# A change to a kernel

A Trainium2 kernel in Tile for eight cores. Each change is traced through the code before it is run; then its result is given, and at the end why.

## The inputs

From the reference program:

~~~python
D_MODEL = 1024
BATCH = 1
SEQ = 512
DEPTH = 1
GRID_W = 64
HEAD_DIM = 64
A_HEADS = D_MODEL // (2 * HEAD_DIM)
A_KV_HEADS = A_HEADS // 4
A_WINDOW = 128
A_BLOCK = 128
B_HEADS = D_MODEL // (2 * HEAD_DIM)
B_KH_MAX = 8
B_KW = 16
D_FF = 4 * D_MODEL
EPS = 1e-6
A_WIDTH = A_HEADS * HEAD_DIM
A_KV_WIDTH = A_KV_HEADS * HEAD_DIM
B_WIDTH = B_HEADS * HEAD_DIM
IN_WIDTH = A_WIDTH + 2 * A_KV_WIDTH + 3 * B_WIDTH + 2 * D_MODEL
DEPTH_2 = 2
N_HEADS = D_MODEL // 128
QK_NOPE_DIM = 64
QK_ROPE_DIM = 32
QK_HEAD_DIM = QK_NOPE_DIM + QK_ROPE_DIM
V_HEAD_DIM = 64
ATTN_WIDTH = N_HEADS * V_HEAD_DIM
Q_LORA_RANK = D_MODEL // 4
KV_LORA_RANK = D_MODEL // 4
ROPE_THETA = 10000.0
Q_BLOCK = 128
FOURIER_WIDTH = D_MODEL // 2
FOURIER_GROUP_DIM = 128
N_FOURIER_GROUPS = FOURIER_WIDTH // FOURIER_GROUP_DIM
N_BRANCHES = 2
NORM_EPS = 1e-6
IN_WIDTH_2 = (Q_LORA_RANK + KV_LORA_RANK + QK_ROPE_DIM + ATTN_WIDTH
            + 2 * FOURIER_WIDTH + N_BRANCHES * D_MODEL)
def setup_float32(seed=0):
    out = dict(first_inputs(seed))
    for name, value in second_inputs(seed + 1).items():
        if name != "x":
            out[name + "_2"] = value
    return out
def setup_float32(seed=0):
    import zlib
    import numpy as np
    out = dict(_drawn_inputs(seed))
    spreads = {}
    factors = {'norm_mix': 8.0,
     'b_gate': 8.0,
     'sink': 8.0,
     'rpb': 6.852,
     'norm_mlp': 3.139,
     'norm_final': 2.822,
     'norm_g_2': 4.31,
     'q_latent_g_2': 8.0,
     'kv_latent_g_2': 8.0,
     'w_uq_2': 3.374,
     'q_head_g_2': 8.0,
     'k_head_g_2': 8.0,
     'b_merge_2': 8.0}
    for name, (base, spread) in spreads.items():
        noise = np.random.default_rng([zlib.crc32(name.encode()), seed]).standard_normal(out[name].shape)
        drawn = base * np.exp(spread * noise) if base else spread * noise
        out[name] = __import__('jax').numpy.asarray(drawn.astype(out[name].dtype))
    for name, factor in factors.items():
        out[name] = (out[name] * factor).astype(out[name].dtype)
    return out
def setup_inputs():
    return {k: jnp.asarray(v).astype(jnp.bfloat16) for k, v in setup_float32(0).items()}
~~~

## The kernel

This version passes the check below. Parts that the changes do not touch are left out, as marked.

~~~python
import contextlib
import numpy as np
import ml_dtypes
import concourse.bass as bass
import concourse.tile as tile
from concourse import mybir
BF = mybir.dt.bfloat16
F32 = mybir.dt.float32
F32R = mybir.dt.float32r
F16 = mybir.dt.float16
ACT = mybir.ActivationFunctionType
AL = mybir.AluOpType
X = mybir.AxisListType.X
AX = ("core_a", "core_b", "hbm")
ALL = [list(range(8))]
EPS = 1e-6
NEG = -1e30
def input_shard_spec():
    return {
        "sink": (None, AX),
        "rpb": (None, AX, None, None),
        "w_up": (None, None, AX),
        "w_down": (None, AX, None),
    }
# ... lines 25 to 84 left out
DBG = None
def kernel(tc, ins, outs):
    nc = tc.nc
    V, S, G, T = nc.vector, nc.scalar, nc.gpsimd, nc.tensor
    D = nc.sync
    pid = nc.sync.partition_id()
    tab = {k: nc.inline_tensor(v, name="tab_" + k) for k, v in _tables().items()}
    ET = mybir.EngineType
    DVE_, ACT_, PE_, POOL_ = ET.DVE, ET.Activation, ET.PE, ET.Pool
    SYNC = mybir.DependencyInfo(mybir.DependencyClass.Sync, mybir.DependencyReason.DATA)
    def dbg(name, ap):
        if DBG is not None and name in DBG:
            d = nc.dram_tensor("dbg_" + name, list(ap.shape), ap.dtype)
            D.dma_start(out=d[:], in_=ap)
    def after(inst, dep):
        tc.add_manual_dep(inst.ins, dep.ins.name, SYNC, reason="load paced behind the exchange")
    recent = []
    def paced(out, in_, gate=None, depth=3):
        i = D.dma_start(out=out, in_=in_)
        if gate is not None:
            after(i, gate)
        if len(recent) >= depth:
            after(i, recent[-depth])
        recent.append(i)
        return i
    es = contextlib.ExitStack()
    with es:
        cp = es.enter_context(tc.sbuf_pool(name="cst", bufs=1))
        wp = es.enter_context(tc.sbuf_pool(name="wts", bufs=1))
        dp = es.enter_context(tc.tile_pool(name="drm", bufs=1, space=bass.MemoryType.DRAM))
        pp = es.enter_context(tc.tile_pool(name="psm", bufs=8, space=bass.MemoryType.PSUM))
        n_ps = [0]
        def PS(shape, dt=F32):
            n_ps[0] += 1
            return pp.tile(shape, dt, name=f"ps{n_ps[0]}", tag="ps")
        mwx = contextlib.ExitStack()
        mw = mwx.enter_context(tc.sbuf_pool(name="mlpw", bufs=1, side="right"))
# ... lines 122 to 124 left out
        lp = l0.enter_context(tc.sbuf_pool(name="l0", bufs=1))
        atp = l0.enter_context(tc.sbuf_pool(name="att0", bufs=1))
        wm = cp.tile([128, 512], BF, name="wm")
        V.memset(wm[:], 0.0)
        def warm(ap, n, cols=512):
            for _ in range(n):
                T.matmul(ap, wm[:, 0:ap.shape[0]], wm[:, 0:cols], start=True, stop=True, skip_group_check=True)
        idb = cp.tile([128, 128], BF, name="idb")
        S.dma_start(out=idb[:], in_=tab["ident"][:, :])
        xt = lp.tile([128, 4, 1024], BF, name="xt", tag="xt")
        for i in range(4):
            D.dma_start(out=xt[:, i, :], in_=ins["x"][0, 128 * i:128 * i + 128, :])
        rowA = cp.tile([8, 128], BF, name="rowA")
        S.dma_start(out=rowA[:], in_=ins["norm_mix"][0].rearrange("(a p) -> a p", p=128))
        rrow = lp.tile([1, 640], BF, name="rrow")
        V.memset(rrow[:], 0.0)
        D.dma_start(out=rrow[0:1, 48:513], in_=ins["rpb"][0].rearrange("h a b -> h (a b)"))
        W = ins["w_in"][0].rearrange("(a p) f -> p a f", p=128)
        wqk = lp.tile([128, 8, 256], BF, name="wqk", tag="Wa")
# ... lines 144 to 146 left out
        rpd = dp.tile([640], BF, name="rpd")
        D.dma_start(out=rpd[:].unsqueeze(0), in_=rrow[:])
        biasA = lp.tile([128, 384], BF, name="biasA")
        D.dma_start(out=biasA[:], in_=tab["biasA"][bass.ds(pid, 1), :, :].rearrange("o p f -> p (o f)"))
        revJ = lp.tile([128, 128], BF, name="revJ")
        D.dma_start(out=revJ[:], in_=tab["revJ"][:, :])
        m8 = lp.tile([128, 2, 64], BF, name="m8")
        D.dma_start(out=m8[:], in_=tab["m8"][:, :, :])
        HHr = lp.tile([128, 14, 64], BF, name="HHr")
# ... lines 156 to 159 left out
        sk = lp.tile([128, 1], BF, name="sk")
        D.dma_start(out=sk[:], in_=ins["sink"][0, 0:1].partition_broadcast(128))
        wv = lp.tile([128, 8, 128], BF, name="wv")
        for dst, off in ((0, (pid // 4) * 64 + 640), (64, pid * 64 + 1792)):
            D.dma_start(out=wv[:, :, dst:dst + 64], in_=W[:, :, bass.ds(off, 64)])
        wg = lp.tile([128, 8, 256], BF, name="wg")
        for dst, off in ((0, pid * 128 + 2304), (128, pid * 128 + 3328)):
            D.dma_start(out=wg[:, :, dst:dst + 128], in_=W[:, :, bass.ds(off, 128)])
        xo = lp.tile([64, 1024], BF, name="xo")
        D.dma_start(out=xo[:], in_=ins["x"][0, bass.ds(pid * 64, 64), :])
        rowB = cp.tile([50, 128], BF, name="rowB")
        G.memset(rowB[:], 0.0)
        D.dma_start(out=rowB[40:42, :], in_=ins["b_gate"][0].rearrange("(b f) -> b f", b=2)[:, bass.ds(pid * 128, 128)])
        perm = lp.tile([128, 3, 128], BF, name="perm")
        D.dma_start(out=perm[:], in_=tab["perm"][:, :, :])
        def small_rows():
            D.dma_start(out=rowB[0:8, :], in_=ins["norm_mlp"][0].rearrange("(a p) -> a p", p=128))
            D.dma_start(out=rowB[8:16, :], in_=ins["norm_final"].rearrange("(a p) -> a p", p=128))
            D.dma_start(out=rowB[16:32, :], in_=ins["norm_g_2"].rearrange("l (a p) -> (l a) p", p=128))
            D.dma_start(out=rowB[32:36, :], in_=ins["q_latent_g_2"].rearrange("l (a p) -> (l a) p", p=128))
            D.dma_start(out=rowB[36:40, :], in_=ins["kv_latent_g_2"].rearrange("l (a p) -> (l a) p", p=128))
            D.dma_start(out=rowB[42:46, :], in_=ins["b_merge_2"].rearrange("l b f -> (l b) f")[:, bass.ds(pid * 128, 128)])
            D.dma_start(out=rowB[46:48, 0:96], in_=ins["q_head_g_2"][:, :])
            D.dma_start(out=rowB[48:50, 0:96], in_=ins["k_head_g_2"][:, :])
        small_rows()
        idf = cp.tile([128, 128], F32, name="idf")
        V.tensor_copy(idf[:], idb[:])
        onef = cp.tile([128, 128], F32, name="onef")
        G.memset(onef[:], 1.0)
        oneb = cp.tile([128, 2], BF, name="oneb")
        G.memset(oneb[:], 1.0)
        oner = cp.tile([128, 2], F32R, name="oner")
        V.tensor_copy(oner[:], onef[:, 0:2])
        mh = cp.tile([128, 8], F32, name="mh")
        G.memset(mh[:], -0.5)
        sel = cp.tile([128, 3, 64], F32, name="sel")
        G.memset(sel[:], 0.0)
        G.memset(sel[:, 1, :], 1.0)
        idh = cp.tile([128, 128], F16, name="idh")
        G.tensor_copy(idh[:], idb[:])
        def rsq(out, in_):
            sh = list(out.shape[1:])
            e = mh[0:out.shape[0], 0:int(np.prod(sh))]
            if len(sh) == 2:
                e = e.rearrange("p (a b) -> p a b", a=sh[0])
            return G.tensor_tensor(out, in_, e, op=AL.pow)
        def rows_to_cols(row, n, name):
            ps = PS([128, n], BF)
            T.transpose(ps[:], row[:], idb[0:n, 0:n])
            t = cp.tile([128, n], F32, name=name)
            V.tensor_copy(t[:], ps[:])
            return t
        xT = lp.tile([128, 8, 512], BF, name="xT")
        st = lp.tile([128, 8], F32, name="st")
        junk = lp.tile([128, 1024], BF, name="junk")
        pw = PS([128, 512])
        warm(pw[:], 5)
        for i in range(4):
            if i == 2:
                gmix = rows_to_cols(rowA, 8, "gmix")
            ps = PS([128, 8, 128], BF)
            for k in range(8):
                T.transpose(ps[:, k, :], xt[:, i, 128 * k:128 * k + 128], idb[:])
            V.tensor_copy(xT[:, :, 128 * i:128 * i + 128], ps[:])
            S.activation(junk[:], xt[:, i, :], ACT.Square, accum_out=st[:, i:i + 1])
        r0 = lp.tile([128, 4], F32, name="r0")
        dg = lp.tile([128, 4, 128], F32, name="dg")
        def fold(w, n, name, off=False, pool_lo=False):
            hi = lp.tile([128, 8, n], BF, name=name + "h", tag={"wg": "Wa"}.get(name, name + "h"))
            lo = lp.tile([128, 8, n], BF, name=name + "l", tag={"wg": "xt"}.get(name, name + "l"))
            def fhi(ks):
                for k in ks:
                    (G if off else V).tensor_scalar(hi[:, k, :], w[:, k, :], gmix[:, k:k + 1], None, op0=AL.mult)
            def flo(ks):
                for k in ks:
                    if pool_lo:
                        if k % 4 == 0:
                            wt = lp.tile([128, 2, n], F32, name="wt", tag="junk")
                        G.tensor_scalar(wt[:, k % 2], w[:, k, :], gmix[:, k:k + 1], None, op0=AL.mult)
                        G.tensor_tensor(lo[:, k, :], wt[:, k % 2], hi[:, k, :], op=AL.subtract)
                        continue
                    V.scalar_tensor_tensor(lo[:, k, :], w[:, k, :], gmix[:, k:k + 1], hi[:, k, :], op0=AL.mult, op1=AL.subtract)
            return (hi, lo), fhi, flo
        mvx = contextlib.ExitStack()
        mvx.enter_context(tc.manual_schedule(engines={DVE_, PE_, ACT_, POOL_}))
        wqkf, fhi, flo = fold(wqk, 256, "wqk")
        wvf, vhi, vlo = fold(wv, 128, "wv", True)
        fhi(range(4))
# ... lines 248 to 251 left out
        flo(range(2, 8))
        V.tensor_tensor(dg[:], idf[:].unsqueeze(1).broadcast_to([128, 4, 128]), r0[:].unsqueeze(2).broadcast_to([128, 4, 128]), op=AL.mult)
        q32 = atp.tile([128, 512], F32, name="q32")
        k32 = atp.tile([128, 512], F32, name="k32")
        qkp = [PS([128, 512]), PS([128, 512])]
        warm(qkp[0][:], 3)
        for kh in range(2):
            for a in range(2):
                for k in range(4 * kh, 4 * kh + 4):
                    T.matmul(qkp[a][:], wqkf[0][:, k, 128 * a:128 * a + 128], xT[:, k, :], start=k == 0, stop=False)
        for a in range(2):
            for k in range(8):
                T.matmul(qkp[a][:], wqkf[1][:, k, 128 * a:128 * a + 128], xT[:, k, :], start=False, stop=k == 7)
            if a == 0:
                ps = PS([128, 512])
                T.matmul(ps[:], onef[:], dg[:].rearrange("p a b -> p (a b)"), start=True, stop=True)
                rB = lp.tile([128, 512], F32, name="rB")
                S.copy(rB[:], ps[:])
        HH = lp.tile([128, 14, 64], BF, name="HH")
        V.tensor_tensor(HH[:], HHr[:], m8[:, 0, :].unsqueeze(1).broadcast_to([128, 14, 64]), op=AL.mult)
        V.tensor_tensor(HH[:], HH[:], m8[:, 1, :].unsqueeze(1).broadcast_to([128, 14, 64]), op=AL.add)
        skf = cp.tile([128, 2], F32, name="skf")
        V.tensor_copy(skf[:, 0:1], sk[:])
        V.tensor_scalar(skf[:, 1:2], sk[:], 8.0, None, op0=AL.mult)
        vhi(range(8))
        vlo(range(4))
        V.tensor_tensor(q32[:], qkp[0][:], rB[:], op=AL.mult)
        vlo(range(4, 6))
        V.tensor_tensor(k32[:], qkp[1][:], rB[:], op=AL.mult)
        vlo(range(6, 8))
        dbg("q32", q32[:])
        wab = {}
        wot = {}
        def load_ab(l, gate=None):
            a = ins["w_proj_a"][0] if l == 0 else ins["w_attn_proj_2"][l - 1]
            b = ins["w_proj_b"][0] if l == 0 else ins["w_fourier_proj_2"][l - 1]
            t = wp.tile([128, 8, 1024], BF, name=f"wab{l}", tag="wab")
            for s_, hf in ((a, 0), (b, 1)):
                r = s_.rearrange("(h d) f -> d h f", d=64)
                for j in range(2):
                    paced(t[64 * hf:64 * hf + 64, 4 * j:4 * j + 4, :], r[:, 4 * j:4 * j + 4, :], gate)
            wab[l] = t
        def load_out(l, gate=None):
            a = ins["w_out"][0] if l == 0 else ins["w_out_2"][l - 1]
            t = wp.tile([128, 8, 1024], BF, name=f"wout{l}", tag="wout")
            r = a.rearrange("(k p) f -> p k f", p=128)
            for j in range(4):
                paced(t[:, 2 * j:2 * j + 2, :], r[:, 2 * j:2 * j + 2, :], gate)
            wot[l] = t
        load_ab(0)
        wups = mw.tile([128, 8, 512], BF, name="wups")
        r_ = ins["w_up"][0].rearrange("(k p) f -> p k f", p=128)
        for j in range(2):
            paced(wups[:, 4 * j:4 * j + 4, :], r_[:, 4 * j:4 * j + 4, :])
        load_out(0)
        wdns = mw.tile([128, 4, 1024], BF, name="wdns")
# ... lines 308 to 310 left out
        wup = mw.tile([128, 8, 512], F32R, name="wup")
        wdn = mw.tile([128, 4, 1024], F32R, name="wdn")
        PA = atp.tile([128, 4, 384], F32, name="PA")
        PB = atp.tile([128, 4, 512], F32, name="PB")
        mx = atp.tile([128, 8], F32, name="mx")
        nb = atp.tile([128, 8], F32, name="nb")
        sm = atp.tile([128, 8], F32, name="sm")
        esk = atp.tile([128, 4], F32, name="esk")
        rc = atp.tile([128, 8], F32, name="rc")
        vr = atp.tile([128, 4, 2, 192], F32R, name="vr")
        G.tensor_copy(vr[:, :, :, 64:128], sel[:, 0, :].unsqueeze(1).unsqueeze(1).broadcast_to([128, 4, 2, 64]))
        kbs = [list(range(max(0, i - 1), min(4, i + 2))) for i in range(4)]
        def scores(i):
            n = 128 * len(kbs[i])
            k0 = 128 * kbs[i][0]
            off = k0 - 128 * (i - 1)
            pa = PS([128, 512])
            pb = PS([128, 512])
            qs = slice(128 * i, 128 * i + 128)
            T.matmul(pa[:, 0:n], q32[0:64, qs], k32[0:64, k0:k0 + n], start=True, stop=True)
            T.matmul(pb[:], q32[64:128, qs], k32[64:128, :], start=True, stop=False)
            T.matmul(pb[:], revJ[:], HH[:, 6 - 2 * i:14 - 2 * i, :], start=False, stop=True)
            V.tensor_tensor_reduce(out=PA[:, i, 0:n], in0=pa[:, 0:n], in1=biasA[:, off:off + n], scale=1.0, scalar=skf[:, 1:2],
                                   op0=AL.add, op1=AL.max, accum_out=mx[:, i:i + 1])
            V.tensor_scalar(nb[:, i:i + 1], mx[:, i:i + 1], -0.125, None, op0=AL.mult)
            V.reduce_max(mx[:, 4 + i:5 + i], pb[:], axis=X)
            V.tensor_scalar(nb[:, 4 + i:5 + i], mx[:, 4 + i:5 + i], -0.125, None, op0=AL.mult)
            S.activation(PA[:, i, 0:n], PA[:, i, 0:n], ACT.Exp, bias=nb[:, i:i + 1], scale=0.125, accum_out=sm[:, i:i + 1])
            S.activation(PB[:, i, :], pb[:], ACT.Exp, bias=nb[:, 4 + i:5 + i], scale=0.125, accum_out=sm[:, 4 + i:5 + i])
        vps = PS([128, 4, 128])
        def values(p, tiles):
            for i in tiles:
                for k in range(8):
                    T.matmul(vps[:, i, :], xT[:, k, 128 * i:128 * i + 128], wvf[p][:, k, :], start=p == 0 and i == 0 and k == 0,
                             stop=p == 1 and i == 3 and k == 7, skip_group_check=True)
        def values_out():
            for i in range(4):
                o = vr[:, i, 0, :].rearrange("p (a b) -> p a b", a=3)[:, 0:3:2, :]
                o2 = vr[:, i, 1, :].rearrange("p (a b) -> p a b", a=3)[:, 0:3:2, :]
                pv = vps[:, i, :].rearrange("p (a b) -> p a b", a=2)
                S.activation(o, pv, ACT.Copy, scale=r0[:, i:i + 1])
                V.scalar_tensor_tensor(o2, pv, r0[:, i:i + 1], o.bitcast(F32), op0=AL.mult, op1=AL.subtract)
        rsb = atp.tile([128, 2, 256], F32, name="rsb")
        y32 = atp.tile([128, 8, 64], F32, name="y32")
        ysd = l0t.tile([128, 8, 128], BF, name="ysd0")
        yrc = l0t.tile([128, 8, 128], BF, name="yrc0")
        kAs = [sorted(set(kbs[2 * p]) | set(kbs[2 * p + 1])) for p in range(2)]
        PTs, dgs = {}, {}
        def pair_t(p):
            i0, i1 = 2 * p, 2 * p + 1
            S.activation(esk[:, i0:i0 + 2], nb[:, i0:i0 + 2], ACT.Exp, bias=skf[:, 0:1])
            V.tensor_tensor(sm[:, i0:i0 + 2], sm[:, i0:i0 + 2], esk[:, i0:i0 + 2], op=AL.add)
            smv = sm[:].rearrange("p (a b) -> p a b", a=2)[:, :, i0:i0 + 2]
            rcv = rc[:].rearrange("p (a b) -> p a b", a=2)[:, :, i0:i0 + 2]
            V.reciprocal(rcv, smv)
            kA = kAs[p]
            dg2 = dgs[p] = atp.tile([128, 4, 128], F32, name="dg2", bufs=2)
            G.tensor_copy(rcp[:, p].rearrange("p (a b) -> p a b", a=2), rcv)
            G.tensor_tensor(dg2[:], idf[:].unsqueeze(1).broadcast_to([128, 4, 128]), rcp[:, p].unsqueeze(2).broadcast_to([128, 4, 128]), op=AL.mult)
            PT = PTs[p] = atp.tile([128, 7, 256], F32R, name="PT", bufs=2)
            for t0, kl, P_, isA in ((0, kA[:2], PA, True), (2, kA[2:], PA, True), (3, [0, 1], PB, False), (5, [2, 3], PB, False)):
                ps = PS([128, 2, 256])
                spans = []
                for n, kb in enumerate(kl):
                    for m, i in enumerate((i0, i1)):
                        if isA and kb not in kbs[i]:
                            continue
                        j = kbs[i].index(kb) if isA else kb
                        T.transpose(ps[:, n, 128 * m:128 * m + 128], P_[:, i, 128 * j:128 * j + 128], idf[:])
                        a = 256 * n + 128 * m
                        if spans and spans[-1][1] == a:
                            spans[-1][1] = a + 128
                        else:
                            spans.append([a, a + 128])
                for a, b in spans:
                    (V.tensor_copy if isA else S.copy)(PT[:, t0:t0 + len(kl)].rearrange("p a b -> p (a b)")[:, a:b],
                                                       ps[:].rearrange("p a b -> p (a b)")[:, a:b])
        def pair_v(p):
            i0, i1 = 2 * p, 2 * p + 1
            kA, PT, dg2 = kAs[p], PTs[p], dgs[p]
            yp_ = PS([128, 256])
            f = True
            for hl in range(2):
                full = [kb for kb in kA if kb in kbs[i0] and kb in kbs[i1]]
                part = [kb for kb in kA if kb not in full]
                for kb in full:
                    T.matmul(yp_[:], vr[:, kb, hl, 0:128], PT[:, kA.index(kb), :], start=f, stop=False, skip_group_check=True)
                    f = False
                for kb in part:
                    m = 0 if kb in kbs[i0] else 1
                    T.matmul(yp_[:, 128 * m:128 * m + 128], vr[:, kb, hl, 0:128], PT[:, kA.index(kb), 128 * m:128 * m + 128], start=False, stop=False, skip_group_check=True)
                for kb in range(4):
                    T.matmul(yp_[:], vr[:, kb, hl, 64:192], PT[:, 3 + kb, :], start=False, stop=hl == 1 and kb == 3, skip_group_check=True)
            ps = PS([128, 256])
            for a in range(2):
                T.matmul(ps[:], sel[:, 1 - a:3 - a, :].rearrange("p a b -> p (a b)"), dg2[:, 2 * a:2 * a + 2].rearrange("p a b -> p (a b)"), start=a == 0, stop=a == 1)
            S.copy(rsb[:, p], ps[:])
            ys = slice(4 * p, 4 * p + 4)
            V.tensor_tensor(y32[:, ys].rearrange("p a b -> p (a b)"), yp_[:], rsb[:, p], op=AL.mult)
            S.copy(ysd[:, ys, 0:64], y32[:, ys])
            V.tensor_tensor(ysd[:, ys, 64:128], y32[:, ys], ysd[:, ys, 0:64], op=AL.subtract)
        rcp = atp.tile([128, 2, 4], F32, name="rcp")
        wgf, ghi, glo = fold(wg, 256, "wg", True, True)
        ghi(range(8))
        values(0, (0, 1))
        scores(0)
        values(0, (2,))
        scores(1)
        values(0, (3,))
        glo(range(4))
        scores(2)
        values(1, (0, 1))
        scores(3)
        values(1, (2, 3))
# ... lines 425 to 427 left out
        glo(range(4, 8))
        for k in range(8):
            G.tensor_copy(wup[:, k, :], wups[:, k, :])
        vec = rows_to_cols(rowB, 50, "vec")
        hb = cp.tile([128, 6], F32, name="hb")
        V.tensor_scalar(hb[:], vec[:, 40:46], 0.5, None, op0=AL.mult)
        tsd = atp.tile([128, 2, 8, 64], F32, name="tsd")
        trc = l0t.tile([128, 2, 8, 64], F32, name="trc0")
        def gate0_mm(ps, g, p):
            for k in range(8):
                T.matmul(ps[:], wgf[p][:, k, 128 * g:128 * g + 128], xT[:, k, :], start=p == 0 and k == 0, stop=p == 1 and k == 7)
        def gate0(ps, g):
            gt = atp.tile([128, 512], F32, name="gt")
            V.tensor_tensor(gt[:], ps[:], rB[:], op=AL.mult)
            S.activation(tsd[:, g].rearrange("p a b -> p (a b)"), gt[:], ACT.Tanh, scale=0.5, bias=hb[:, g:g + 1])
        A2A = dict(rearrange="R p S f -> S p R f")
        AG = dict(repeat="R p f -> S p R f")
        pg = PS([128, 512])
        gate0_mm(pg, 0, 0)
        pair_v(0)
        pair_v(1)
        gate0_mm(pg, 0, 1)
        dbg("y32", y32[:])
        with tc.collective(replica_groups=ALL, shared_outs=[yrc[:], trc[:]], sems=3) as cc:
            inc = cc.remote_dma_broadcast_einops(yrc[:], ysd[:], remote_sem=cc.sems[0], **A2A)
            gate0(pg, 0)
            pg = PS([128, 512])
            vecb = cp.tile([128, 4], BF, name="vecb")
            V.tensor_copy(vecb[:], vec[:, 46:50])
            gq = cp.tile([128, 3, 2], F32, name="gq")
            ps = PS([128, 3, 2])
            for a in range(3):
                c = 0 if a == 0 else 2
                T.matmul(ps[:, a, :], perm[:, a, :], vecb[:, c:c + 2], start=True, stop=True)
            V.tensor_copy(gq[:], ps[:])
            xoT = l0t.tile([128, 8, 64], F32, name="xoT")
# ... lines 464 to 467 left out
            gate0_mm(pg, 1, 0)
            gate0_mm(pg, 1, 1)
            inc1 = cc.remote_dma_broadcast_einops(trc[:, 0], tsd[:, 0], remote_sem=cc.sems[1], **A2A)
            gate0(pg, 1)
            inc2 = cc.remote_dma_broadcast_einops(trc[:, 1], tsd[:, 1], remote_sem=cc.sems[2], **A2A)
            cc.wait_inc(cc.sems[0], inc, acquire=[yrc[:]])
            cc.wait_inc(cc.sems[1], inc1, acquire=[trc[:, 0]])
            cc.wait_inc(cc.sems[2], inc2, acquire=[trc[:, 1]])
        for k in range(4):
            for j in range(2):
                G.tensor_copy(wdn[:, k, 512 * j:512 * j + 512], wdns[:, k, 512 * j:512 * j + 512])
        mvx.close()
        l0.close()
        tp = es.enter_context(tc.sbuf_pool(name="tmp", bufs=1))
        def vb(c, n):
            return vec[:, c:c + n].unsqueeze(2).broadcast_to([128, n, 64])
        def proj(l, yr, npass, tga, tgb, w=0):
            md = []
            merged = None
            for hf in range(2):
                ya = PS([128, 4, 64])
                yb = PS([128, 4, 64])
                if hf == 0 and w:
                    warm(ya[:].rearrange("p a b -> p (a b)"), w, 256)
                    warm(yb[:].rearrange("p a b -> p (a b)"), w, 256)
# ... lines 493 to 502 left out
                ma = tp.tile([128, 4, 64], F32, name="ma", bufs=2)
                mb = tp.tile([128, 4, 64], F32, name="mb", bufs=2)
                mt = tp.tile([128, npass, 4, 64], BF if npass == 2 else F16, name=f"md{npass}", bufs=2)
# ... lines 506 to 508 left out
                if npass == 2:
                    V.tensor_tensor(ma[:], ma[:], mb[:], op=AL.add)
                    S.copy(mt[:, 0], ma[:])
                    V.tensor_tensor(mt[:, 1], ma[:], mt[:, 0], op=AL.subtract)
                else:
                    V.tensor_tensor(mt[:, 0], ma[:], mb[:], op=AL.add)
                md.append(mt)
            return md, merged
        def wout(l, md, npass):
# ... lines 518 to 520 left out
            for kh, mos in ((0, (0, 1)), (1, (0,)), (1, (1,))):
                for k in range(4):
                    for p in range(npass):
                        for mo in mos:
                            for mm in range(4):
                                m = 4 * mo + mm
                                T.matmul(po[mo][:, mm, :], wot[l][:, 4 * kh + k, 128 * m:128 * m + 128], md[kh][:, p, k, :],
                                         start=kh == 0 and k == 0 and p == 0 and mm == 0, stop=kh == 1 and k == 3 and p == npass - 1 and mm == 3,
                                         skip_group_check=True)
            return po
        W2 = {}
        def w2_early(l, wq, gate, prep=True):
            w = ins["w_in_2"][l].rearrange("(a p) f -> p a f", p=128)
            lat = wq.tile([128, 8, 544], BF, name=f"wlat{l}")
            for j in range(2):
                paced(lat[:, 4 * j:4 * j + 4, :], w[:, 4 * j:4 * j + 4, 0:544], gate)
            pe = wq.tile([128, 8, 128], BF, name=f"wpe{l}")
            uqs = wq.tile([128, 2, 8, 96], BF, name=f"uqs{l}")
            paced(uqs[:], ins["w_uq_2"][l].rearrange("(k p) (h f) -> p k h f", p=128, f=96), gate)
            uq = wq.tile([128, 2, 8, 128], BF, name=f"uq{l}")
            ukv = None
            if prep:
                ukv = wq.tile([128, 2, 1024], BF, name=f"ukv{l}")
# ... lines 544 to 549 left out
        def w2_prep(l, r):
            lat, pe, uq, ukv, uqs = r
            for d, s_ in ((0, 512), (16, 528), (32, 512), (48, 528), (64, 528), (80, 512), (96, 528), (112, 512)):
                G.tensor_copy(pe[:, :, d:d + 16], lat[:, :, s_:s_ + 16])
            for k in range(2):
                G.tensor_copy(uq[:, k, :, 0:96], uqs[:, k])
                G.tensor_copy(uq[:, k, :, 96:112], uqs[:, k, :, 80:96])
                G.tensor_copy(uq[:, k, :, 112:128], uqs[:, k, :, 64:80])
        def w2_col(l, wq, gate):
            w = ins["w_in_2"][l].rearrange("(a p) f -> p a f", p=128)
            col = wq.tile([128, 8, 512], BF, name=f"wcol{l}")
            for dst, off, n in ((128, (pid // 2) * 128 + 1056, 128), (0, pid * 64 + 544, 64), (64, pid * 64 + 1568, 64),
                                (256, pid * 128 + 2080, 128), (384, pid * 128 + 3104, 128)):
                paced(col[:, :, dst:dst + n], w[:, :, bass.ds(off, n)], gate)
            return (col,)
        cpl = es.enter_context(tc.sbuf_pool(name="c2", bufs=1))
        gfg = cpl.tile([128, 8], F32, name="gfg")
        V.tensor_tensor(gfg[:], vec[:, 8:16], vec[:, 16:24], op=AL.mult)
        def rope_load(l, pool, gate):
            t = pool.tile([128, 3, 512], F32, name=f"rope{l}")
            paced(t[:], tab["rope"][:, :, :], gate)
            return t
        md, merged0 = proj(0, yrc, 2, trc[:, 0], trc[:, 1])
        po = wout(0, md, 2)
        x1 = cp.tile([128, 8, 64], F32, name="x1")
        x2 = cp.tile([128, 8, 64], F32, name="x2")
        mlx = contextlib.ExitStack()
        mp = mlx.enter_context(tc.sbuf_pool(name="mlp", bufs=1))
        xs = mp.tile([128, 8, 64], F32R, name="xs")
        sq = mp.tile([128, 8, 64], BF, name="sq")
# ... lines 580 to 586 left out
        def tokbc(r, n, w=0):
            d = tp.tile([64, n, 64], F32, name=f"tokd{n}", bufs=2)
            V.tensor_tensor(d[:], idf[0:64, 0:64].unsqueeze(1).broadcast_to([64, n, 64]), r.unsqueeze(2).broadcast_to([64, n, 64]), op=AL.mult)
            ps = PS([128, n, 64])
            warm(ps[:].rearrange("p a b -> p (a b)"), w, 64 * n)
            T.matmul(ps[:], onef[0:64, :], d[:], start=True, stop=True)
            return ps
        xps = [(0, 1), (1, 2), (2, 4), (4, 6), (6, 8)]
        xe = [mp.tile([128, 8, b - a, 64], F32R, name=f"xe{j}", tag=f"xe{j}") for j, (a, b) in enumerate(xps)]
# ... lines 596 to 602 left out
        vv = tp.tile([64, 2], F32, name="vv")
        def token_var():
            ps = PS([64, 1])
            for k in range(8):
                T.matmul(ps[:], sq[:, k, :], oneb[:, 0:1], start=k == 0, stop=k == 7)
            V.tensor_scalar(vv[:, 0:1], ps[:], 1.0 / 1024, EPS, op0=AL.mult, op1=AL.add)
            V.tensor_scalar(vv[:, 1:2], vv[:, 0:1], vv[:, 0:1], EPS, op0=AL.mult, op1=AL.mult)
        def token_var2():
            vps = tokbc(vv[:, 0:1], 1)
            vB = mp.tile([128, 64], F32, name="vB")
            S.copy(vB[:], vps[:, 0, :])
            for j, (a, b) in enumerate(pieces):
                V.tensor_tensor(rvs[j][:, 8].rearrange("p (a b) -> p a b", b=64), x1[:, a:b], vB[:].unsqueeze(1).broadcast_to([128, b - a, 64]), op=AL.mult)
        rvs = [mp.tile([128, 9, 64 * (b - a)], F32, name=f"rv{a}") for j, (a, b) in enumerate(pieces)]
# ... lines 617 to 626 left out
        u = mp.tile([128, 4, 512], F32R, name="u")
        for m in range(4):
            ur = mp.tile([128, 512], F32, name="ur", bufs=2)
# ... lines 630 to 638 left out
        def layer_begin(l, first):
            s = L()
            s.l, s.first, s.np = l, first, 2 if l == 0 else 1
            s.n = 0
            s.sq = tp.tile([128, 2, 8, 64], BF, name="lsq0")
            s.ht = tp.tile([128, 8, 64], F32, name="lht")
            s.g = gfg if first else vec[:, 16 + 8 * l:24 + 8 * l]
            s.hs = tp.tile([128, s.np, 8, 64], BF if s.np == 2 else F16, name=f"lhs{s.np}")
            return s
        def feed_hi(s, x, a, b, fast=False):
# ... lines 649 to 659 left out
            E_ = V if fast else G
# ... lines 661 to 687 left out
        def down_mm(ms):
            for m in ms:
                pd[m] = PS([128, 512])
            for k in range(4):
                for m in ms:
                    i_ = T.matmul(pd[m][:], wdn[:, k, 128 * m:128 * m + 128], u[:, k, :], start=k == 0, stop=k == 3)
            return i_
        with tc.collective(replica_groups=ALL, shared_outs=[t[:, 0:8] for t in rvs], sems=5) as cc:
            incs = []
            sds = [mp.tile([128, 8, b - a, 64], F32, name=f"sd{j}", tag=f"xe{(j + 2) % 5}") for j, (a, b) in enumerate(pieces)]
            def stage(m, E_):
                j = [j for j, (a, b) in enumerate(pieces) if a <= m < b][0]
                a, b = pieces[j]
                E_(sds[j][:, :, m - a, :], pd[m][:].rearrange("p (a b) -> p a b", a=8))
                if m == b - 1:
                    incs.append(cc.remote_dma_broadcast_einops(rvs[j][:, 0:8], sds[j][:].rearrange("p a b c -> p a (b c)"), remote_sem=cc.sems[j], **A2A))
# ... lines 704 to 721 left out
            dft = w2p.tile([128, 2, 4, 512], F16, name="dft")
            cd = w2p.tile([128, 128], F16, name="cd")
            onr = w2p.tile([128, 128], F32R, name="onr")
# ... lines 725 to 728 left out
            uk1 = w2p.tile([128, 2, 1024], BF, name="ukv1")
            def reduce(j):
                a, b = pieces[j]
                if j == 3:
                    r = rvs[j]
                    for h in (4, 2, 1):
                        G.tensor_tensor(r[:, 0:h], r[:, 0:h], r[:, h:2 * h], op=AL.add)
                    return G.tensor_tensor(x2[:, a], r[:, 0], r[:, 8], op=AL.add)
                return V.tensor_reduce(out=x2[:, a:b].rearrange("p a b -> p (a b)"), in_=rvs[j][:].rearrange("p r f -> p f r"), op=AL.add, axis=X)
# ... lines 738 to 749 left out
        def layer(s, xin, on_k, mid, late):
            mls = contextlib.ExitStack()
            mls.enter_context(tc.manual_schedule(engines={DVE_, PE_, ACT_, POOL_}))
            r = layer_(s, xin, on_k, mid, late, mls)
            return r
        def layer_(s, xin, on_k, mid, late, mls):
            l, first, npass = s.l, s.first, s.np
            lat, pe, uq, ukv, col = W2[l]
            h16 = yp.tile([128, 8, 64], F16, name="h16", tag="h16")
            he = [yp.tile([128, 8, 256], F16, name=f"he{a}", tag=f"he{a}") for a in range(2)]
            kps = yp.tile([128, 64], F32, name="kps")
            kpr = yp.tile([128, 2, 8, 64], F32, name="kpr")
            qd = yp.tile([128, 8, 64], F32, name="qd", tag="E")
            qr = yp.tile([128, 8, 64], F32, name="qr")
            kd = yp.tile([128, 8, 64], F32, name="kd", tag="C")
            kr = yp.tile([128, 8, 64], F32, name="kr")
            xn = xin
            with tc.collective(replica_groups=ALL, shared_outs=[he[0][:], he[1][:], kpr[64:128], qr[:], kr[:]], sems=5) as cc:
                def heads(c):
                    ps = PS([128, 8, 64])
                    for p in range(npass):
                        for k in range(2):
                            for h in range(8):
                                wt = uq[:, k, h, :] if c == 0 else ukv[:, k, 128 * h:128 * h + 128]
                                T.matmul(ps[:, h, :], wt, ls[:, p, c + k, :], start=p == 0 and k == 0 and h == 0,
                                         stop=p == npass - 1 and k == 1 and h == 7, skip_group_check=True)
                    return ps
                lsq = yp.tile([128, 4, 64], F32R, name="lsq", tag="lsq")
                S.activation(lsq[:], s.pl[:, 0:4], ACT.Square)
                t = yp.tile([64, 2], F32, name="t")
                rt = yp.tile([64, 2], F32, name="rt")
                if first:
                    V.tensor_scalar(t[:, 1:2], s.st[:, 0:1], 1.0 / 1024, vv[:, 1:2], op0=AL.mult, op1=AL.add)
                    te = yp.tile([64, 1], F32, name="te")
# ... lines 784 to 788 left out
                le = yp.tile([64, 1], F32, name="le")
                V.tensor_scalar(le[:], t[:, 0:1], EPS, None, op0=AL.mult)
                lg = yp.tile([128, 4, 64], F32, name="lg", tag="lg")
                V.tensor_tensor(lg[:].rearrange("p (a b) c -> p a b c", a=2), s.pl[:, 0:4].rearrange("p (a b) c -> p a b c", a=2),
                                vec[:, 32:40].rearrange("p (a b) -> p a b", a=2)[:, :, 2 * l:2 * l + 2].unsqueeze(3).broadcast_to([128, 2, 2, 64]), op=AL.mult)
                ls = yp.tile([128, npass, 4, 64], BF if npass == 2 else F16, name=f"ls{npass}")
# ... lines 795 to 801 left out
                lt = yp.tile([64, 2], F32, name="lt")
                V.tensor_scalar(lt[:], ps[:, :, 0], 1.0 / 256, le[:], op0=AL.mult, op1=AL.add)
                lr = yp.tile([64, 2], F32, name="lr")
# ... lines 805 to 813 left out
                rkp = yp.tile([128, 64], F32, name="rkp")
                S.copy(rkp[:], rps[:, 0, :])
                lrb = yp.tile([128, 2, 64], F32, name="lrb")
# ... lines 817 to 844 left out
            cols = ((pu, 128), (pz, 0), (pg0, 256), (pg1, 384))
            def cmk(c, ks):
                pc, off = cols[c]
                for k in ks:
                    T.matmul(pc[:], col[:, k, off:off + 128], he[k // 4][:, :, 64 * (k % 4):64 * (k % 4) + 64], start=k == 0, stop=k == 7)
            def cmm(c, a):
                cmk(c, range(4 * a, 4 * a + 4))
            fl = lambda t: t.rearrange("p a b -> p (a b)")
            ks = yp.tile([128, 512], F32R, name="ks", tag="lsq")
            kc = yp.tile([128, 512], F32, name="kc", tag="A")
            k1 = yp.tile([128, 512], F32, name="k1", tag="B")
            qs = yp.tile([128, 512], F32R, name="qs", tag="lg")
            hr = yp.tile([128, 2, 4], F32, name="hr8")
            ht8 = yp.tile([128, 2, 4], F32, name="ht8")
            qt = F32 if l == 0 else F16
            kp = kc if l == 0 else yp.tile([128, 512], F16, name="kp16")
            qp = yp.tile([128, 512], qt, name=f"qp{l}")
# ... lines 862 to 875 left out
            v16 = yp.tile([128, 512], F16, name="v16")
# ... lines 877 to 880 left out
            u16 = yp.tile([128, 512], F16, name="u16")
# ... lines 882 to 887 left out
            dk = yp.tile([128, 4, 128], bt, name=f"dk{l}", tag="dk")
# ... lines 889 to 892 left out
            rkB = yp.tile([128, 512], F32, name="rkB", tag="lsq")
            S.copy(rkB[:], pkr[:])
            vt = yp.tile([128, 4, 64], F16, name="vt")
# ... lines 896 to 898 left out
            def score(i):
                ps = PS([128, 512])
                T.matmul(ps[:], qp[:, 128 * i:128 * i + 128], kp[:], start=True, stop=True)
                pss.append(ps)
            score(0)
            score(1)
            if first:
                rx = tokbc(rt[:, 1:2], 1)
                rxs = yp.tile([128, 64], F32, name="rxs")
                S.copy(rxs[:], rx[:, 0, :])
            if first:
                xn = cp.tile([128, 8, 64], F32, name="x3")
# ... lines 911 to 918 left out
            tz = yp.tile([128, 512], F32, name="tz", tag="A" if l else "C")
            sc = 96.0 ** -0.5
            rq = yp.tile([128, 2, 4], F32, name="rq")
            V.tensor_scalar(rq[:, 1], hr[:, 0], -sc, None, op0=AL.mult)
            V.tensor_scalar(rq[:, 0], hr[:, 0], sc, None, op0=AL.mult)
            P = yp.tile([128, 4, 512], F16, name="P", tag="P")
            mx = yp.tile([128, 4], F32, name="mx2")
            nb = yp.tile([128, 4], F32, name="nb2")
            sm = yp.tile([128, 4], F32, name="sm2")
            rc = yp.tile([128, 4], F32, name="rc2")
            ys = yp.tile([128, 8, 64], F16, name="ys")
            gsd = yp.tile([128, 2, 8, 64], F16, name="gsd", tag="gsd")
            def gate(g, pg):
                S.activation(gsd[:, g], pg[:], ACT.Tanh, scale=0.5, bias=hb[:, 2 + 2 * l + g:3 + 2 * l + g])
            def softmax(i):
                sn = yp.tile([128, 512], F32, name="sn", bufs=2)
                V.tensor_tensor_reduce(out=sn[:], in0=pss[i][:], in1=rkB[:], scale=1.0, scalar=-3.0e38, op0=AL.mult, op1=AL.max,
                                       accum_out=mx[:, i:i + 1])
                V.tensor_tensor(nb[:, i:i + 1], mx[:, i:i + 1], rq[:, 1, i:i + 1], op=AL.mult)
                S.activation(P[:, i, :], sn[:], ACT.Exp, bias=nb[:, i:i + 1], scale=rq[:, 0, i:i + 1], accum_out=sm[:, i:i + 1])
            def norm(i):
                V.reciprocal(rc[:, i:i + 1], sm[:, i:i + 1])
                V.tensor_scalar(P[:, i, :], P[:, i, :], rc[:, i:i + 1], None, op0=AL.mult)
            PT = yp.tile([128, 4, 512], F16, name="PT")
            def transp(i):
                pt = PS([128, 4, 128], F16)
                for kb in range(4):
                    T.transpose(pt[:, kb, :], P[:, i, 128 * kb:128 * kb + 128], idh[:])
                return lambda: V.tensor_copy(PT[:, :, 128 * i:128 * i + 128], pt[:])
            ab = yp.tile([128, 4, 128], F16, name="ab")
# ... lines 949 to 964 left out
            zz = yp.tile([128, 512], F32, name="zz", tag="B")
# ... lines 966 to 983 left out
            def pvmm(i):
                for kb in range(4):
                    T.matmul(of[0:64, 128 * i:128 * i + 128], vt[:, kb, :], PT[:, kb, 128 * i:128 * i + 128], start=kb == 0, stop=kb == 3, skip_group_check=True)
# ... lines 987 to 999 left out
            yr = yp.tile([128, 8, 64], F16, name="yr")
            trc = yp.tile([128, 2, 8, 64], F16, name="trc2")
            with tc.collective(replica_groups=ALL, shared_outs=[yr[:], trc[:]], sems=2) as cc:
# ... lines 1003 to 1008 left out
                cc.wait_inc(cc.sems[1], i_y, acquire=[yr[:]])
                cc.wait_inc(cc.sems[0], i_g, acquire=[trc[:]])
            if not first:
                mid()
# ... lines 1013 to 1016 left out
        def l1_loads(g):
            load_ab(1, g)
            load_out(1, g)
            paced(uk1[:], ins["w_ukv_2"][1].rearrange("(k p) f -> p k f", p=128), g)
        def l1_late(g):
            W2[1] = w2l["e"][:3] + (uk1,) + w2_col(1, w2p, g)
        def l1_mid():
            w2_prep(1, w2l["e"])
# ... lines 1025 to 1028 left out
        x4 = cp.tile([128, 8, 64], F32, name="x4")
# ... lines 1030 to 1036 left out
        def l2_loads(g):
            load_ab(2, g)
            load_out(2, g)
        def l2_mid():
            w2l["x4h"] = x4h = yp.tile([128, 8, 64], F16, name="x4h", tag="h16")
            G.tensor_scalar(x4h[:], x4[:], 2.0, None, op0=AL.mult)
        _, md = layer(lay1, x4, l2_loads, l2_mid, nop)
        x4h = w2l["x4h"]
        ob = yp.tile([64, 4, 256], BF, name="ob", tag="gsd")
        og = [yp.tile([64, 8, 256], BF, name=f"og{j}", tag=("A", "B", "C", "E")[j]) for j in range(4)]
# ... lines 1047 to 1066 left out
~~~

## The check

Each version is built for the chip and then run in the instruction-level simulator with its race detector on. The run must end, and the outputs must be finite and agree with the reference within bounds. A version can fail by a data race, a semaphore race, a deadlock, NaN or inf, wrong values, a read of memory that it has not written, or a refusal by the build. The simulator fills memory that was never written with NaN and refuses most reads of bytes that still belong to an earlier tile. Tile gives a tile its slot at its first write; tiles of one tag take their slots in the order in which the code first writes them, while other ready work may be reordered; a deadlock over slots is found when the kernel is built.

## Change 1, to the kernel above

~~~diff
--- before.py
+++ after.py
@@ -224,26 +224,20 @@
             S.activation(junk[:], xt[:, i, :], ACT.Square, accum_out=st[:, i:i + 1])
         r0 = lp.tile([128, 4], F32, name="r0")
         dg = lp.tile([128, 4, 128], F32, name="dg")
-        def fold(w, n, name, off=False, pool_lo=False):
-            hi = lp.tile([128, 8, n], BF, name=name + "h", tag={"wg": "Wa"}.get(name, name + "h"))
-            lo = lp.tile([128, 8, n], BF, name=name + "l", tag={"wg": "xt"}.get(name, name + "l"))
+        def fold(w, n, name):
+            hi = lp.tile([128, 8, n], BF, name=name + "h")
+            lo = lp.tile([128, 8, n], BF, name=name + "l")
             def fhi(ks):
                 for k in ks:
-                    (G if off else V).tensor_scalar(hi[:, k, :], w[:, k, :], gmix[:, k:k + 1], None, op0=AL.mult)
+                    V.tensor_scalar(hi[:, k, :], w[:, k, :], gmix[:, k:k + 1], None, op0=AL.mult)
             def flo(ks):
                 for k in ks:
-                    if pool_lo:
-                        if k % 4 == 0:
-                            wt = lp.tile([128, 2, n], F32, name="wt", tag="junk")
-                        G.tensor_scalar(wt[:, k % 2], w[:, k, :], gmix[:, k:k + 1], None, op0=AL.mult)
-                        G.tensor_tensor(lo[:, k, :], wt[:, k % 2], hi[:, k, :], op=AL.subtract)
-                        continue
                     V.scalar_tensor_tensor(lo[:, k, :], w[:, k, :], gmix[:, k:k + 1], hi[:, k, :], op0=AL.mult, op1=AL.subtract)
             return (hi, lo), fhi, flo
         mvx = contextlib.ExitStack()
         mvx.enter_context(tc.manual_schedule(engines={DVE_, PE_, ACT_, POOL_}))
         wqkf, fhi, flo = fold(wqk, 256, "wqk")
-        wvf, vhi, vlo = fold(wv, 128, "wv", True)
+        wvf, vhi, vlo = fold(wv, 128, "wv")
         fhi(range(4))
         flo(range(2))
         V.tensor_scalar(st[:, 4:8], st[:, 0:4], 1.0 / 1024, EPS, op0=AL.mult, op1=AL.add)
@@ -274,11 +268,9 @@
         V.tensor_copy(skf[:, 0:1], sk[:])
         V.tensor_scalar(skf[:, 1:2], sk[:], 8.0, None, op0=AL.mult)
         vhi(range(8))
+        V.tensor_tensor(q32[:], qkp[0][:], rB[:], op=AL.mult)
         vlo(range(4))
-        V.tensor_tensor(q32[:], qkp[0][:], rB[:], op=AL.mult)
-        vlo(range(4, 6))
         V.tensor_tensor(k32[:], qkp[1][:], rB[:], op=AL.mult)
-        vlo(range(6, 8))
         dbg("q32", q32[:])
         wab = {}
         wot = {}
@@ -298,6 +290,9 @@
             for j in range(4):
                 paced(t[:, 2 * j:2 * j + 2, :], r[:, 2 * j:2 * j + 2, :], gate)
             wot[l] = t
+        xTr = mw.tile([128, 8, 512], F32R, name="xTr", tag="wdn")
+        for k in range(8):
+            G.tensor_copy(xTr[:, k, :], xT[:, k, :])
         load_ab(0)
         wups = mw.tile([128, 8, 512], BF, name="wups")
         r_ = ins["w_up"][0].rearrange("(k p) f -> p k f", p=128)
@@ -309,7 +304,8 @@
         for j in range(2):
             paced(wdns[:, 2 * j:2 * j + 2, :], r_[:, 2 * j:2 * j + 2, :])
         wup = mw.tile([128, 8, 512], F32R, name="wup")
-        wdn = mw.tile([128, 4, 1024], F32R, name="wdn")
+        for k in range(8):
+            G.tensor_copy(wup[:, k, :], wups[:, k, :])
         PA = atp.tile([128, 4, 384], F32, name="PA")
         PB = atp.tile([128, 4, 512], F32, name="PB")
         mx = atp.tile([128, 8], F32, name="mx")
@@ -365,8 +361,8 @@
             V.reciprocal(rcv, smv)
             kA = kAs[p]
             dg2 = dgs[p] = atp.tile([128, 4, 128], F32, name="dg2", bufs=2)
-            G.tensor_copy(rcp[:, p].rearrange("p (a b) -> p a b", a=2), rcv)
-            G.tensor_tensor(dg2[:], idf[:].unsqueeze(1).broadcast_to([128, 4, 128]), rcp[:, p].unsqueeze(2).broadcast_to([128, 4, 128]), op=AL.mult)
+            V.tensor_copy(rcp[:, p].rearrange("p (a b) -> p a b", a=2), rcv)
+            V.tensor_tensor(dg2[:], idf[:].unsqueeze(1).broadcast_to([128, 4, 128]), rcp[:, p].unsqueeze(2).broadcast_to([128, 4, 128]), op=AL.mult)
             PT = PTs[p] = atp.tile([128, 7, 256], F32R, name="PT", bufs=2)
             for t0, kl, P_, isA in ((0, kA[:2], PA, True), (2, kA[2:], PA, True), (3, [0, 1], PB, False), (5, [2, 3], PB, False)):
                 ps = PS([128, 2, 256])
@@ -410,32 +406,25 @@
             S.copy(ysd[:, ys, 0:64], y32[:, ys])
             V.tensor_tensor(ysd[:, ys, 64:128], y32[:, ys], ysd[:, ys, 0:64], op=AL.subtract)
         rcp = atp.tile([128, 2, 4], F32, name="rcp")
-        wgf, ghi, glo = fold(wg, 256, "wg", True, True)
-        ghi(range(8))
+        wgr = lp.tile([128, 8, 256], F32R, name="wgr", tag="xt")
+        for k in range(8):
+            S.activation(wgr[:, k, :], wg[:, k, :], ACT.Copy, scale=gmix[:, k:k + 1])
         values(0, (0, 1))
-        scores(0)
-        values(0, (2,))
-        scores(1)
-        values(0, (3,))
-        glo(range(4))
-        scores(2)
-        values(1, (0, 1))
-        scores(3)
-        values(1, (2, 3))
+        for i in range(4):
+            scores(i)
+        values(0, (2, 3))
+        values(1, range(4))
         pair_t(0)
         values_out()
         pair_t(1)
-        glo(range(4, 8))
-        for k in range(8):
-            G.tensor_copy(wup[:, k, :], wups[:, k, :])
         vec = rows_to_cols(rowB, 50, "vec")
         hb = cp.tile([128, 6], F32, name="hb")
         V.tensor_scalar(hb[:], vec[:, 40:46], 0.5, None, op0=AL.mult)
         tsd = atp.tile([128, 2, 8, 64], F32, name="tsd")
         trc = l0t.tile([128, 2, 8, 64], F32, name="trc0")
-        def gate0_mm(ps, g, p):
-            for k in range(8):
-                T.matmul(ps[:], wgf[p][:, k, 128 * g:128 * g + 128], xT[:, k, :], start=p == 0 and k == 0, stop=p == 1 and k == 7)
+        def gate0_mm(ps, g, ks):
+            for k in ks:
+                T.matmul(ps[:], wgr[:, k, 128 * g:128 * g + 128], xTr[:, k, :], start=k == 0, stop=k == 7)
         def gate0(ps, g):
             gt = atp.tile([128, 512], F32, name="gt")
             V.tensor_tensor(gt[:], ps[:], rB[:], op=AL.mult)
@@ -443,15 +432,17 @@
         A2A = dict(rearrange="R p S f -> S p R f")
         AG = dict(repeat="R p f -> S p R f")
         pg = PS([128, 512])
-        gate0_mm(pg, 0, 0)
+        gate0_mm(pg, 0, range(8))
         pair_v(0)
+        gate0(pg, 0)
         pair_v(1)
-        gate0_mm(pg, 0, 1)
         dbg("y32", y32[:])
         with tc.collective(replica_groups=ALL, shared_outs=[yrc[:], trc[:]], sems=3) as cc:
             inc = cc.remote_dma_broadcast_einops(yrc[:], ysd[:], remote_sem=cc.sems[0], **A2A)
-            gate0(pg, 0)
             pg = PS([128, 512])
+            gate0_mm(pg, 1, range(8))
+            inc1 = cc.remote_dma_broadcast_einops(trc[:, 0], tsd[:, 0], remote_sem=cc.sems[1], **A2A)
+            gate0(pg, 1)
             vecb = cp.tile([128, 4], BF, name="vecb")
             V.tensor_copy(vecb[:], vec[:, 46:50])
             gq = cp.tile([128, 3, 2], F32, name="gq")
@@ -465,14 +456,11 @@
             for k in range(8):
                 T.transpose(ps[:, k, :], xo[:, 128 * k:128 * k + 128], idb[0:64, 0:64])
             V.tensor_copy(xoT[:], ps[:])
-            gate0_mm(pg, 1, 0)
-            gate0_mm(pg, 1, 1)
-            inc1 = cc.remote_dma_broadcast_einops(trc[:, 0], tsd[:, 0], remote_sem=cc.sems[1], **A2A)
-            gate0(pg, 1)
             inc2 = cc.remote_dma_broadcast_einops(trc[:, 1], tsd[:, 1], remote_sem=cc.sems[2], **A2A)
             cc.wait_inc(cc.sems[0], inc, acquire=[yrc[:]])
             cc.wait_inc(cc.sems[1], inc1, acquire=[trc[:, 0]])
             cc.wait_inc(cc.sems[2], inc2, acquire=[trc[:, 1]])
+        wdn = mw.tile([128, 4, 1024], F32R, name="wdn", tag="wdn")
         for k in range(4):
             for j in range(2):
                 G.tensor_copy(wdn[:, k, 512 * j:512 * j + 512], wdns[:, k, 512 * j:512 * j + 512])
~~~

### Trace

**Step 1. Hunks in order.**
- `fold` loses `off` and `pool_lo`. The `Wa`, `xt` and `junk` tag mappings go, and hi and lo are both made on `V`. `wvf` is built the same way.
- After `vhi(range(8))` the q32 product moves ahead of `vlo(range(4))`. The lines `vlo(range(4, 6))` and `vlo(range(6, 8))` are deleted.
- New `xTr` [128,8,512] F32R in pool `mw`, tag `wdn`, filled by `G` from `xT`.
- `wdn` is no longer made here. The `wup` copies move up to this place.
- In `pair_t`, `rcp` and `dg2` move from `G` to `V`.
- `wgf` is replaced by `wgr` [128,8,256] F32R, tag `xt`, written by `S`. Scores and values are reordered, and `gate0_mm` now takes `ks`.
- `gate0(pg, 0)` moves before the collective. `gate0_mm(pg, 1, ...)`, `inc1` and `gate0(pg, 1)` move up inside it.
- `wdn` is created after the collective with tag `wdn`.

**Step 2. fold and its tags.** For `wqk`, the old `{"wg": "Wa"}.get(name, name + "h")` gave `wqkh`, and the default tag from `name=name + "h"` is again `wqkh`. The same holds for `wqkl`, `wvh` and `wvl`, so no tag changes for these. `Wa` now holds only `wqk`, and `junk` only the Square output. No space is added. `V.tensor_scalar` with a [128,1] F32 `gmix` column is the form `wqk` already used on the same engine.

**Step 3. Which k of each folded weight is written?** For `wqk`, the lo half gets `flo(range(2))` (shown as diff context) and `flo(range(2, 8))`, so k = 0..7. The hi half has `fhi(range(4))` printed. For `wv`, `vhi(range(8))` writes hi k = 0..7. The lo half has `vlo(range(4))` only, so k = 0, 1, 2, 3.

Question: does another line write `wvl[:, 4:8, :]`? The old text did so through `vlo(range(4, 6))` and `vlo(range(6, 8))`, and both carry a minus sign. No added line in any hunk calls `vlo`. The later added lines use `wgr`, `xTr`, `values` and `scores`.

The left-out lines need a look. Lines 248 to 251 hold four lines, and the diff context gives the first two: `flo(range(2))` and the `st[:, 4:8]` scalar. The other two are not printed, but `r0` must be computed there before `dg` reads it, and `wqk` hi k = 4..7 must be written before the matmuls read it. Those needs account for two lines. They are unchanged in any case, and the old code wrote lo k = 4..7 by its own explicit calls afterwards. Lines 308 to 310 are largely visible as the `wdns` load, and lines 425 to 427 are `pair_t(0)`, `values_out()`, `pair_t(1)`. So no printed line writes `wvl` for k = 4..7.

**Step 4. Is the unwritten half read?** `values(p, tiles)` runs `for k in range(8)` and reads `wvf[p][:, k, :]`. The call `values(1, range(4))` has p = 1, so it reads `wvf[1]`, the lo tile.
- First trip, i = 0, k = 0: written.
- k = 3: written, the last index that `vlo(range(4))` covers.
- k = 4: `wvl[:, 4, :]`, bytes 1024 to 1279 of the tile in each partition, with no writer.
- Last trip, i = 3, k = 7: bytes 1792 to 2047, no writer.

The tile got its slot at the first write, k = 0, so the whole tile belongs to `wvl`, but half of it was never filled. Its tag has one tile, and `lp` is an early pool with no printed predecessor in that space, so the simulator's fill is there: NaN. The product accumulates into `vps[:, i, :]` for every i. `values_out` carries it to `vr`, `pair_v` to `y32`, and the exchange to all cores. This happens on every schedule.

**Step 5. xTr and wdn in one slot.** Both take 16 KiB per partition (8·512·4 and 4·1024·4), and the old default tag was already `wdn`, so `mw` does not grow. `xTr` is read by `gate0_mm(pg, 0, range(8))` and `gate0_mm(pg, 1, range(8))`. The first write of `wdn` comes after the collective, later in the code than both, so the release of `xTr` precedes it. `down_mm` reads `wdn` only after that assignment.

**Step 6. wgr in xt.** `xt` is 4·1024·2 = 8 KiB and `wgr` is 8·256·4 = 8 KiB. The last printed readers of `xt` are the transposes and the Square activations, long before. The `ACT.Copy` with a per-partition `scale` and an F32R output has the shape used in `values_out`. All eight k are written by the loop. `wg` is loaded by two DMAs into columns 0:128 and 128:256, so it is complete.

**Step 7. Matmul operands and PSUM.** `gate0_mm` pairs F32R with F32R, 128 by 512, exactly one 2 KiB bank, with `start=k == 0` and `stop=k == 7` over a single run of 8. `vps` sets start only at i = 0, k = 0. The Trainium skill's PSUM page says that this clears the bank's written bits, so the later i first overwrite and then add. Interleaved `scores` use other tiles. Live PSUM tiles in code order are about three or four of eight (`vps`, `pa`, `pb`, or `pg`, `yp_`, `ps`), so no slot cycle arises.

**Step 8. wup moved.** The `wups` DMAs are issued above the copy in both halves (k 0..3, 4..7), ungated. `G` waits for them, and no printed DMA among these waits on a later `G` instruction. This costs time only.

**Step 9. rcp and dg2 on V.** `idf` and `rcp` are SBUF operands starting at partition 0, so both inputs share a quadrant. The reciprocal feeding the copy on the same engine is a tracked dependency. `rcp` is bound before the first `pair_t` call.

**Step 10. The collective.** `gate0(pg, 0)` writes `tsd[:, 0]` before `inc1` reads it. `gate0(pg, 1)` writes the disjoint `tsd[:, 1]`, which `inc2` then reads. Three increments still go to `sems[0]`, `sems[1]`, `sems[2]`, each with its own wait. `vecb`, `gq` and `xoT` are unaffected by the order.

**Step 11. Weighing.** One fault stands: lo k = 4..7 of the `wv` fold is read by `values(1, range(4))` with no writer. It is certain on every schedule and comes before anything the later hunks touch. Its direct form is a read of never-written memory. The NaN that would spread into `vps` and the outputs is the consequence, so a NaN report is the nearest alternative. The reuse of the `wdn` and `xt` slots is closed by code order. The forecast is a failure by reading unwritten bytes of `wvl`.

Verdict before the run: it reads memory that it has not written, or goes out of bounds (chance of passing: 3 in 100).

### Result

The version read memory that it had not written, or went out of bounds.

~~~text
concourse.bass_interp.WorkerFailure: Worker process crashed during simulation: 1 (exit code 1), 2 (exit code 1), 3 (exit code 1), 4 (exit code 1), 5 (exit code 1), 6 (exit code 1), 7 (exit code 1), 8 (exit code 1)
Worker 1 raised RuntimeError: Attempt to read data for sbuf tensor wvl_255 (id: 38) accessed memory that's uninitialized
(The other workers' errors are in this exception's `raised`, and on stderr.)
~~~

## Trying a fix

Steps 3 and 4 found this fault. The message's `wvl_255` is the lo tile of `fold(wv, 128, "wv")`. Deleting `vlo(range(4, 6))` and `vlo(range(6, 8))` left k = 4..7 unwritten, and `values(1, range(4))` reads them; all eight workers crashed.

~~~diff
--- before.py
+++ after.py
@@ -272,4 +272,5 @@
         vlo(range(4))
         V.tensor_tensor(k32[:], qkp[1][:], rB[:], op=AL.mult)
+        vlo(range(4, 8))
         dbg("q32", q32[:])
         wab = {}
~~~

With `vlo(range(4, 8))` after the `k32` product, all eight k of the lo tile are written before `values(1, range(4))` reads them. No tile is added, and `wv`, `gmix` and the hi half are complete by then. The remaining risk is a second fault that the crash hid: the `xTr` and `wdn` slot, `wgr` in `xt`, or the F32R gate products. Their sizes and code order hold, so a pass is likely. Chance of passing: 90 in 100.

The patched version passed the check.

The pass confirms that the missing `vlo` calls were the only fault the check meets on this version; the patched version was not run on a chip. The patch cures the fault: it restores the writes and keeps the rest of the change. The same call directly after `vlo(range(4))` would also fill the tile. No run tested the `xTr`, `wgr` or `wup` hunk alone.

## Why change 1 failed

The rule comes from the message: bytes that a matmul reads as its operand, as with `wvl` here, must be written before they are read. The passing kernel was protected by the two deleted calls, which completed the ranges that `vlo(range(4))` leaves open.

On a chip, not run here, the code would do harm too: the matmuls would add leftover bytes in place of the correction for half of the contraction.

The trace in hindsight. The forecast was right, and Steps 3 and 4 decided it. Step 11 is false where it says the fault "comes before anything the later hunks touch". The `xTr` and `wup` copies, the `wgr` activations and `scores` all stand earlier in the code than `values(1, range(4))`. Step 3 partly rested on left-out lines, but the failing run shows that none of them had written all of the bytes that were read, and the patched version passes with the one added call. The result shows that the check stops at the read itself, so the spread of NaN in step 4 was not run. The slot reuse in steps 5 and 6 raised no complaint in the patched version, in the simulator only.

To carry over. When a change reorders or drops calls that fill a tile in index ranges, add up the ranges still called and compare them with the loop that reads the tile.
